# A change to a kernel

A Trainium2 kernel in raw Bass. Each change is traced through the code before it is run; then its result is given, and at the end why.

## The inputs

From the reference program:

~~~python
D_MODEL = 1024
BATCH = 1
SEQ = 512
DEPTH = 2
A_HEADS = 16
A_KV_HEADS = 4
A_HEAD_DIM = 64
A_REP = A_HEADS // A_KV_HEADS
IDX_HEADS = 8
IDX_DIM = 64
IDX_TOPK_MAX = 256
Q_BLOCK = 128
A_Q = A_HEADS * A_HEAD_DIM
A_KV = A_KV_HEADS * A_HEAD_DIM
A_IN = A_Q + 2 * A_KV + IDX_HEADS * IDX_DIM + IDX_DIM + IDX_HEADS
A_SPLITS = (A_Q, A_Q + A_KV, A_Q + 2 * A_KV, A_Q + 2 * A_KV + IDX_HEADS * IDX_DIM,
            A_Q + 2 * A_KV + IDX_HEADS * IDX_DIM + IDX_DIM)
B_HEADS = 4
B_DK = D_MODEL // 2 // B_HEADS
B_DV = D_MODEL // B_HEADS
B_GATE_RANK = 16
B_GATE_TAU = 16.0
B_CHUNK = 64
B_QK = B_HEADS * B_DK
B_V = B_HEADS * B_DV
B_IN = 2 * B_QK + 2 * B_V + B_GATE_RANK
B_SPLITS = (B_QK, 2 * B_QK, 2 * B_QK + B_V, 2 * B_QK + 2 * B_V)
D_FF = 4 * D_MODEL
ROPE_THETA = 500000.0
ROT_DIM = A_HEAD_DIM // 4
LN_EPS = 1e-5
RMS_EPS = 1e-6
DN_ALPHA = (2 * DEPTH) ** 0.25
DN_BETA = (8 * DEPTH) ** -0.25
N_A_LAYERS = (DEPTH + 1) // 2
N_B_LAYERS = DEPTH // 2
DEPTH_2 = 1
def setup_inputs(seed=0):
    out = dict(first_inputs(seed))
    for name, value in second_inputs(seed + 1).items():
        if name != "x":
            out[name + "_2"] = value
    return out
def setup_inputs(seed=0):
    import zlib
    import numpy as np
    out = dict(_drawn_inputs(seed))
    spreads = {}
    factors = {'b_b_a': 5.668,
     'b_g_norm': 8.0,
     'norm_mix_g_2': 8.0,
     'q_norm_g_2': 8.0,
     'k_norm_g_2': 8.0,
     'conv_b_2': 200.0,
     'mlstm_norm_g_2': 31.79,
     'norm_ffn_g_2': 11.503,
     'final_norm_g_2': 22.954}
    for name, (base, spread) in spreads.items():
        noise = np.random.default_rng([zlib.crc32(name.encode()), seed]).standard_normal(out[name].shape)
        drawn = base * np.exp(spread * noise) if base else spread * noise
        out[name] = jnp.asarray(drawn.astype(out[name].dtype))
    for name, factor in factors.items():
        out[name] = (out[name] * factor).astype(out[name].dtype)
    return out
~~~

## The kernel

This version passes the check below. Parts that the changes do not touch are left out, as marked.

~~~python
from contextlib import ExitStack
import numpy as np
import concourse.bass as bass
from concourse import mybir
F = mybir.dt.float32
R = mybir.dt.float32r
I32 = mybir.dt.int32
U8 = mybir.dt.uint8
ALU = mybir.AluOpType
ACT = mybir.ActivationFunctionType
AX = mybir.AxisListType.X
P = 128
T = 4
SEQ = 512
# ... lines 15 to 23 left out
C_ID, C_CB, C_CBT, C_ONE, C_INV, C_RC, C_RS = 0, 128, 256, 384, 512, 520, 776
C_END = 1032
def constants():
# ... lines 27 to 33 left out
    inv = np.float32(10000.0) ** (-np.arange(0, 32, 2, dtype=np.float32) / np.float32(32))
# ... lines 35 to 48 left out
        self.sem, self.n, self.value = sem, 0, {}
    def up(self, *names):
        self.n += 1
        for name in names:
            self.value[name] = self.n
        return self.sem, 1
    def at(self, name):
        return self.sem, self.value.get(name, 0)
# ... lines 57 to 63 left out
    def wait_ge(self, sem, value):
        if value > self.seen.get(sem.name, 0):
            self.seen[sem.name] = value
            self.engine.wait_ge(sem, value)
class Count:
    def wait_ge(self, sem, value):
        return self
    def then_inc(self, sem, by):
        return self
# ... lines 73 to 77 left out
class Banks:
    def __init__(self):
        self.of, self.read = {}, {}
        self.restart()
    def restart(self):
        self.order, self.user, self.before = list(range(8)), [None] * 8, {}
    def take(self, name, hold=False):
        b = self.order.pop(0)
        if not hold:
            self.order.append(b)
        self.before[name], self.user[b], self.of[name] = self.user[b], name, b
        return b
    def drop(self, name):
        self.order.append(self.of[name])
    def free(self, name, sem):
        return self.read.get(self.before[name], (sem, 0))
# ... lines 94 to 104 left out
    def take(self, prepare, look=1):
        i = self.used
        while i in self.ada_of:
            i += 1
        self.used = i + 1
        self.reach(prepare, look)
        return i
# ... lines 112 to 226 left out
def program(nc, x, positions, a_w_in, a_w_o, b_w_in, b_w_a2, b_b_a, b_g_norm, b_w_o, ln_mix_g, ln_mix_b,
# ... lines 228 to 231 left out
    with ctx:
        def sb(name, shape, dt=F):
            return ctx.enter_context(nc.sbuf_tensor(name, shape, dt))
        def sem(name):
            return ctx.enter_context(nc.semaphore(name))
        h = sb("h", [P, T, D])
        xh = sb("xh", [P, 8, SEQ], R)
        xl = sb("xl", [P, 8, SEQ], R)
# ... lines 240 to 242 left out
        with nc.sbuf_tensor("rz", [P, T, 1024], F) as rz:
            pass
        uh = sb("uh", [P, 2, 4, SEQ], R)
        with nc.sbuf_tensor("pl", [P, 8, SEQ], F) as pl:
            pass
        ul = sb("ul", [P, 2, 4, SEQ], R)
        C = sb("C", [P, C_END])
# ... lines 250 to 259 left out
        rot = sb("rot", [P, 2, T, 16])
        iw = sb("iw", [P, T, 8])
        m8 = sb("m8", [P, 8])
        att = sb("att", [P, 3, 16, T])
# ... lines 264 to 272 left out
        with nc.sbuf_tensor("A", [P, 13344], F) as A:
# ... lines 274 to 279 left out
        bank = [ctx.enter_context(nc.psum_tensor(f"bank{i}", [P, 512], F)) for i in range(8)]
        sums = nc.dram_tensor("sums", (8, 2, T, P), F, kind="Internal").ap()
        s_gemm = Signal(sem("s_gemm"))
        s_turn = Signal(sem("s_turn"))
        s_mm = Signal(sem("s_mm"))
        s_high = Signal(sem("s_high"))
        s_xhigh = Signal(sem("s_xhigh"))
        s_act = Signal(sem("s_act"))
        s_low = Signal(sem("s_low"))
        s_xlow = Signal(sem("s_xlow"))
        s_xhalf = Signal(sem("s_xhalf"))
        s_row = Signal(sem("s_row"))
        s_step = Signal(sem("s_step"))
        s_plow = Signal(sem("s_plow"))
        s_pool = Signal(sem("s_pool"))
        s_raw = [sem(f"s_raw{i}") for i in range(NRAW)]
        s_h = [sem(f"s_h{t}") for t in range(T)]
        s_in = sem("s_in")
        s_ident = sem("s_ident")
# ... lines 299 to 305 stand in the diff
        banks = Banks()
        chunks, slot_of, ada_of, mixed, core2 = weight_plan(a_w_in, a_w_o, b_w_in, b_w_o, mlp_w_up, mlp_w_down, w_ada_2, w_in_2, w_out_2,
                                            w_gate_2, w_up_2, w_down_2)
        slots = [(wh[:, 0], wl[:, 0]), (wh[:, 1], wl[:, 1]), (wh2, wl2), (wh3, wl3), (wal[:, 0], wal[:, 1])]
# ... lines 310 to 321 left out
        ident = C[:, C_ID:C_ID + P]
# ... lines 323 to 340 left out
        small_loads = [(posi[:, :], posn), (A[:, 12288:13312], lmask), (col(0, 80), cols[:, 0:80]), (col(256, 64), cols[:, 80:144]),
                       (GNC, cols[:, 192:200]), (MNC, cols[:, 200:204]), (BADA, cols[:, 144:192]),
                       (GB, gate_b_2[0].partition_broadcast(P))]
# ... lines 344 to 358 left out
        cosd, sind = rot[:, 0, :, :], rot[:, 1, :, :]
        qT = A[:, 0:4096].rearrange("p (j s) -> p j s", j=8)
# ... lines 361 to 365 left out
        tmp = A[:, 9216:11264].rearrange("p (t n) -> p t n", t=T)
# ... lines 367 to 369 left out
        picked = gb[:, 1024:1536]
        rel = [A[:, 11264 + 512 * i:11776 + 512 * i] for i in range(4)]
        def by_pool(i):
# ... lines 373 to 379 stand in the diff
        gk_ = A[:, 2048:4096].rearrange("p (h s) -> p h s", h=4)
        gv = A[:, 4096:8192].rearrange("p (t n) -> p t n", t=T)
        bb = A[:, 8192:10240].rearrange("p (h s) -> p h s", h=4)
# ... lines 383 to 407 left out
        PB2 = [rawf[:, 4096 + 512 * i:4608 + 512 * i] for i in range(3)] + [pl[:, 3]]
# ... lines 409 to 423 left out
        def tensor_program(pe):
# ... lines 425 to 433 left out
            def turn(key, src, nt, ready):
                for j in range(nt):
                    b = banks.take((key, j))
                    w.wait_ge(*banks.free((key, j), s_act.sem))
# ... lines 438 to 440 left out
                    step.then_inc(*s_turn.up((key, j)))
            def gemm_tok(key, n, x_key, ticks=0, last_ticks=None, after=None, before=None, x_ready=None):
# ... lines 443 to 445 left out
                while k0 < 8:
# ... lines 447 to 452 left out
                    for t in range(T):
# ... lines 454 to 457 left out
                        if k0 == 0:
                            w.wait_ge(*banks.free((key, t), s_act.sem))
                        for k in range(nk):
# ... lines 461 to 463 left out
                            w.wait_ge(*s_xlow.at(x_ready(t, kk) if x_ready else (x_key, kk)))
# ... lines 465 to 478 left out
            def gemm_T(key, x_key, ticks=0, at_end=None):
# ... lines 480 to 484 left out
                for j in range(max(1, ncol // P)):
                    o = bank[banks.take((key, j))][0:n, :]
                    w.wait_ge(*banks.free((key, j), s_act.sem))
                    c = slice(j * P, j * P + n)
                    for k in range(8):
                        w.wait_ge(*s_xlow.at((x_key, k)))
# ... lines 491 to 500 left out
            def panel_row(key, hi, lo, k0, ready, nk, first, i, t):
                for c in range(2):
                    H, L = parts(i[c])[0:2]
                    if first:
                        banks.take((key, t, c))
                        w.wait_ge(*banks.free((key, t, c), s_act.sem))
# ... lines 507 to 524 left out
            def turn_row(key, t, src, ready):
                for q in range(4):
                    name = (key, t // 2, q)
                    if t % 2 == 0:
                        banks.take(name, True)
                        w.wait_ge(*banks.free(name, s_act.sem))
# ... lines 531 to 551 left out
            def cross(row_key, hi, lo, k0, k_ready, nk, first, x_key, groups, src, ready):
# ... lines 553 to 565 left out
                for p in range(2):
                    cols = slice(256 * p, 256 * p + 256)
                    for key, i in taken if p == 0 else taken[2:] + taken[:2]:
                        H, L, nk_, ncol = parts(i)
                        n, nj = min(P, ncol), max(1, ncol // P)
                        if p == 0:
                            w.wait_ge(*low_of(i))
                            for j in range(nj):
                                banks.take((key, j), True)
                                w.wait_ge(*banks.free((key, j), s_act.sem))
                        for k in range(8):
                            w.wait_ge(*s_xlow.at((x_key, p, k)))
# ... lines 578 to 590 left out
            def first_half(key, hi, lo, ready, look=1):
# ... lines 592 to 594 left out
                for c in range(2):
# ... lines 596 to 598 left out
                    for t in range(T):
                        o = bank[banks.of[key, t, c]][:, :]
                        w.wait_ge(*banks.free((key, t, c), s_act.sem))
# ... lines 602 to 608 left out
            def first_by_pairs(key, x_key, src, ready):
                i = [cur.take(skip), cur.take(skip, 2)]
                for p in range(2):
                    for c in range(2):
                        H, L, nk, ncol = parts(i[c])
                        w.wait_ge(*low_of(i[c]))
                        for t in (2 * p, 2 * p + 1):
                            b = banks.take((key, t, c), True)
                            w.wait_ge(*banks.free((key, t, c), s_act.sem))
                            for k in range(nk):
                                w.wait_ge(*s_xlow.at((x_key, p, k)))
# ... lines 620 to 627 left out
            def ada_sum():
                while cur.owed:
                    r = cur.owed.pop()
                    b = banks.take(("ada", r))
                    w.wait_ge(*banks.free(("ada", r), s_act.sem))
# ... lines 633 to 637 left out
            def ada_turn():
                while summed:
                    r = summed.pop()
                    b = banks.take(("adaT", r))
                    w.wait_ge(*banks.free(("adaT", r), s_act.sem))
# ... lines 643 to 645 left out
                    step.then_inc(*s_turn.up(("adaT", r)))
            def down(key, n, nf, last=False, look=1):
# ... lines 648 to 650 left out
                else:
                    for c in range(2):
# ... lines 653 to 655 left out
                        w.wait_ge(*s_xlow.at((key, "u", n)))
                        for t in range(T):
                            name = ((key, "down", n), t, c)
                            o = bank[banks.take(name)][:, :]
                            w.wait_ge(*banks.free(name, s_act.sem))
# ... lines 661 to 667 left out
                s_gemm.mark((key, "u read", n))
# ... lines 669 to 674 left out
            def attend(key, bufs, PTs, qv, kv_, vv_, nheads, grp, causal, q_ready):
                N = nheads * T // 2
# ... lines 677 to 679 left out
                def scores(u):
# ... lines 681 to 684 left out
                    for i in (2 * u, 2 * u + 1):
                        w.wait_ge(*banks.free((key, "s", i), s_act.sem))
# ... lines 687 to 693 left out
                def turn_p(i):
                    n = width(i // 2 % T)
                    b = banks.take((key, "p", i))
                    w.wait_ge(*banks.free((key, "p", i), s_act.sem))
                    if key == "A":
                        w.wait_ge(*s_act.at((key, "exp", i)))
                    else:
                        w.wait_ge(*(s_pool if by_pool(i) else s_step).at((key, "norm", i)))
                    for kb in range(n // P):
                        step = pe.transpose(bank[b][:, kb * P:(kb + 1) * P], bufs[i % NB][:, kb * P:(kb + 1) * P], ident)
                    step.then_inc(*s_turn.up((key, "p", i)))
                def outs(j, g):
                    if g == 0:
                        banks.take((key, "o", j), True)
                        w.wait_ge(*banks.free((key, "o", j), s_act.sem))
# ... lines 709 to 715 left out
                        for p in range(2):
                            step = pe.matmul(o[64 * p:64 * p + 64, c], vv_(kb, (2 * j + p) // grp), PTs[p][:, kb, c],
                                             start=kb == 0, stop=kb == last)
# ... lines 719 to 724 stand in the diff
                        scores(u)
                    g = u - lag
# ... lines 727 to 732 stand in the diff
                    yield
            def warm(n):
                b = banks.take(("warm", n))
                w.wait_ge(*banks.free(("warm", n), s_act.sem))
                w.wait_ge(s_ident, 16)
                for _ in range(n):
                    step = pe.transpose(bank[b][:, 0:P], ident, ident)
                step.then_inc(*s_turn.up(("warm", n)))
                banks.read["warm", n] = s_turn.at(("warm", n))
# ... lines 742 to 753 left out
            w.wait_ge(*banks.free("ikT", s_act.sem))
            w.wait_ge(*s_act.at(("ik", 0)))
            for t in range(T):
                step = pe.transpose(bank[b][:, t * 72:(t + 1) * 72], ikf[:, t * P:(t + 1) * P], ident[0:72, 0:72])
            step.then_inc(*s_turn.up("ikT"))
            turn("iqT", tmp, 4, s_step.at("rot iq"))
            turn("ikT2", kd1, 1, s_step.at("rot ik"))
            for t in range(1, T):
                n = P * (t + 1)
                for hh in range(8):
                    half = slice(64 * (hh % 2), 64 * (hh % 2) + 64)
                    b = banks.take(("index", t, hh))
                    w.wait_ge(*banks.free(("index", t, hh), s_act.sem))
# ... lines 767 to 774 left out
            jobs.append(later("kT", kd, s_pool.at("rot k")))
            gemm_tok(("q", 0), 512, "x", 2)
            jobs.append(later(("qT", 0), tmp, s_pool.at("rot q")))
            def a_ready(hd):
                return [s_act.at((("qT", hd // 8), 3)), s_act.at(("kT", 3)), s_act.at(("kv", T - 1))]
            heads = attend("A", PB1, PT1, qT, kT, lambda kb, g: vt[:, kb, g * 64:g * 64 + 64], 16, 4, True, a_ready)
            gemm_tok(("q", 1), 512, "x", 2, after=lambda t: t and next(heads))
            assert not jobs
            for n, _ in enumerate(heads):
                if n == 1:
                    turn(("qT", 1), tmp, 4, s_pool.at("rot q1"))
# ... lines 786 to 793 left out
            for q in range(4):
                b = banks.take(("zz", q))
                w.wait_ge(*banks.free(("zz", q), s_act.sem))
# ... lines 797 to 801 left out
            def levels():
                for i in range(len(UNITS) + 4):
                    if 0 <= i - 3 < len(UNITS):
# ... lines 805 to 807 left out
                        w.wait_ge(*banks.free(("lv", i - 3), s_act.sem))
# ... lines 809 to 819 left out
            def decays(c):
                yield from idle(2)
                b = banks.take(("kdT", c))
                w.wait_ge(*banks.free(("kdT", c), s_act.sem))
# ... lines 824 to 826 left out
                step.then_inc(*s_turn.up(("kdT", c)))
            def chunks_of_gla():
# ... lines 829 to 832 left out
                for c in range(4):
                    QE, KD, AT = wb[c % 2], wb[2 + c % 2], ATs[c]
                    for f in range(2):
                        if c < 3:
                            b = banks.take(("st", c, f), True)
                            w.wait_ge(*banks.free(("st", c, f), s_act.sem))
# ... lines 839 to 845 left out
                        w.wait_ge(*banks.free(("go", c, f), s_act.sem))
# ... lines 847 to 1057 left out
        def scalar_program(act):
# ... lines 1059 to 1061 left out
            def high(i):
# ... lines 1063 to 1065 left out
                if i == 0:
                    w.wait_ge(s_first, 16)
                    act.activation(wh[:, 0, 0:n // 2], raw[:, 0, 0:n // 2], ACT.Copy).then_inc(*s_high.up("first"))
                    w.wait_ge(*landed(i))
                    act.activation(wh[:, 0, n // 2:n], raw[:, 0, n // 2:n], ACT.Copy).then_inc(*s_high.up(i))
# ... lines 1071 to 1074 left out
                if lent.get(i) == "o1":
                    w.wait_ge(*s_mm.at(("A", "o", 7, 1)))
                    if slot_of[i] == 3:
                        w.wait_ge(*s_xlow.at(("A", "o", 7)))
                elif lent.get(i) == "o2":
                    w.wait_ge(*s_turn.at(("y", "row", T - 1)))
                elif lent.get(i) == "o3":
                    w.wait_ge(*s_turn.at(("ymT", 3)))
                act.activation(slots[slot_of[i]][0][:, 0:n], raw[:, i % NRAW, 0:n], ACT.Copy).then_inc(*s_high.up(i))
            def turned_to(key, nt, dst):
                for j in range(nt):
                    w.wait_ge(*s_turn.at((key, j)))
                    act.activation(dst[:, j, :], bank[banks.of[key, j]][:, :], ACT.Copy).then_inc(*s_act.up((key, j)))
# ... lines 1088 to 1129 left out
            def scaled(dst, ps, gain, shift, k, signal, name):
                if shift is None:
                    act.activation(dst, ps, ACT.Copy, scale=gain[:, k:k + 1]).then_inc(*signal.up(name))
                else:
                    act.activation(dst, ps, ACT.Identity, bias=shift[:, k:k + 1], scale=gain[:, k:k + 1]).then_inc(*signal.up(name))
            def half(x_key, p, gain, shift):
                for k in range(8):
                    name, n = ((x_key, p, k // 2), 2) if p < 2 else ((x_key, "alone", p, k // 4), 4)
                    m = SEQ // n
                    w.wait_ge(*s_turn.at(name))
                    ps = bank[banks.of[name]][:, (k % n) * m:(k % n) * m + m]
                    if k > 3:
                        w.wait_ge(*s_xlow.at((x_key, p, k - 4)))
                    elif p:
                        w.wait_ge(*s_xlow.at((x_key, 0 if p < 3 else 2, k + 4)))
# ... lines 1145 to 1147 left out
                    else:
                        scaled(xh[:, k, span(p)], ps, gain, shift, k, s_xhigh, (x_key, p, k))
# ... lines 1150 to 1169 left out
            def copy_to(name, dst, ps, scale=1.0):
                act.activation(dst, ps, ACT.Copy, scale=scale).then_inc(*s_act.up(name))
                banks.read[name] = s_act.at(name)
            def rms_sum(key, t, junk, x_key=None):
                w.wait_ge(*s_row.at((key, "h", t)))
                w.wait_ge(*s_act.now())
                if x_key and t > 1:
                    w.wait_ge(*s_turn.at((x_key, "row", t - 2)))
                act.activation(junk, h[:, t, :], ACT.Square, accum_out=ssq[:, t, 0:1]).then_inc(*s_act.up((key, "sq", t)))
            def rms_row(key, t, dst):
                w.wait_ge(*s_row.at((key, "root", t)))
                w.wait_ge(*s_act.at((key, "sq", t)))
                act.activation(dst(t), h[:, t, :], ACT.Copy, scale=ln_rs[:, t:t + 1]).then_inc(*s_act.up((dst_name[key], t)))
            def mlp(key, look):
                def evict(j, ps, n, q):
                    i = 2 * q + j
                    if n:
                        w.wait_ge(*s_xlow.at((key, "u4", n - 1, i)))
                    act.activation(rb[:, i, :], ps, ACT.Relu).then_inc(*s_act.up((key, "relu", n, i)))
                    banks.read[(key, "up", n, q), j] = s_act.at((key, "relu", n, i))
                    w.wait_ge(*s_step.at((key, "square", n, i)))
                    if n > 1:
                        w.wait_ge(*s_gemm.at((key, "u read", n - 2)))
                    act.activation(uh[:, n % 2, i, :], rb[:, i, :], ACT.Copy).then_inc(*s_xhigh.up((key, "u", n, i)))
# ... lines 1194 to 1202 left out
                        ada_copy()
            def ada_copy():
                while cur.owed:
# ... lines 1206 to 1217 stand in the diff
                            hd = 2 * j + i % 2
                            pb = bufs[i % NB][:, 0:P * (t + 1) if causal else SEQ]
                            w.wait_ge(*s_step.at((key, "max", i)))
                            act.activation(pb, pb, ACT.Exp, bias=nmx[:, hd, t:t + 1], scale=-1.0,
                                           accum_out=sm[:, hd, t:t + 1]).then_inc(*s_act.up((key, "exp", i)))
                    g = u - lag
                    if 0 <= g < N:
                        j, t = g // T, g % T
                        n = P * (t + 1) if causal else SEQ
                        w.wait_ge(*s_turn.at((key, "p", 2 * g)))
                        if j:
                            w.wait_ge(*s_mm.at((key, "o", j - 1, t // 2)))
# ... lines 1230 to 1241 stand in the diff
                    name = ("x", "alone", t, q)
                    w.wait_ge(*s_turn.at(name))
                    act.activation(xh[:, 4 * q:4 * q + 4, t * P:(t + 1) * P], bank[banks.of.get(name, 0)][:, :].rearrange("p (k s) -> p k s", k=4),
                                   ACT.Copy).then_inc(*s_xhigh.up(("x", t, q)))
# ... lines 1246 to 1252 left out
            gemm_tok("iq", 512, lambda t, ps: copy_to(("iq", t), tmp[:, t, :], ps))
            gemm_T("ik", lambda j, ps: copy_to(("ik", 0), ikf, ps))
            pi = bank[banks.of["ikT"] if "ikT" in banks.of else 0][:, 0:72 * T].rearrange("p (t n) -> p t n", t=T)
            w.wait_ge(*s_turn.at("ikT"))
            for q in range(2):
                act.activation(kd1[:, :, q * 64:(q + 1) * 64], pi[:, :, 0:64], ACT.Copy).then_inc(*s_act.up())
            copy_to("ikT", iw[:, :, :], pi[:, :, 64:72], 8.0 ** -0.5)
# ... lines 1260 to 1262 left out
            for t in range(1, T):
                n = P * (t + 1)
                for hh in range(8):
# ... lines 1266 to 1270 left out
                    banks.read["index", t, hh] = s_act.at(("index", t, hh))
                    n_rel += 1
            def evict_kv(t, ps):
# ... lines 1274 to 1276 left out
                for q in range(2):
                    act.activation(kv_[:, :, q, :], pk, ACT.Copy).then_inc(*s_act.up())
                copy_to(("kv", t), vt[:, t, :], ps[:, 256:512])
            def later(key, nt, dst):
                yield from idle(3)
                turned_to(key, nt, dst)
            gemm_tok("kv", 512, evict_kv, 3)
            jobs.append(later("kT", 4, kT))
# ... lines 1285 to 1292 stand in the diff
            for n, _ in enumerate(heads):
                if n == 1:
                    turned_to(("qT", 1), 4, qT[:, 4:8, :])
            first_half(3)
# ... lines 1297 to 1300 left out
            copy_to(("al", 0), alow, bank[banks.of["al", 0]][0:16, :])
            def evict_qk(n, j):
                i = 2 * n + j
                w.wait_ge(*s_gemm.at((("qk", n), j)))
                copy_to((("qk", n), j), gq[:, i, :] if i < 4 else gk_[:, i - 4, :], bank[banks.of[("qk", n), j]][:, :],
# ... lines 1306 to 1321 left out
            def levels():
                for i in range(len(UNITS) + 4):
                    if i < len(UNITS) and UNITS[i][1] < 7:
                        w.wait_ge(*s_pool.at(("lv", i)))
# ... lines 1326 to 1332 left out
            def decays(c):
# ... lines 1334 to 1346 left out
                w.wait_ge(*s_turn.at(("kdT", c)))
                copy_to(("kdT", c), KD, bank[banks.of.get(("kdT", c), 0)][:, :].rearrange("p (h s) -> p h s", h=4))
# ... lines 1349 to 1419 left out
            def gates(d):
                p = slice(32 * d, 32 * d + 4)
                w.wait_ge(*s_turn.at(("gi", d)))
                w.wait_ge(*(s_act.at(("kT2", 1)) if d == 0 else s_turn.at(("gc", 0))))
                act.activation(A[p, 0:512], bank[banks.of.get(("gi", d), 0)][0:4, :], ACT.Copy).then_inc(*s_act.up(("gi", d)))
                banks.read["gi", d] = s_act.at(("gi", d))
                w.wait_ge(*s_turn.at(("gf", d)))
# ... lines 1427 to 1429 left out
                w.wait_ge(*s_turn.at(("gc", d)))
                act.activation(acol[:, d, :, :], bank[b][:, 0:16].rearrange("p (t h) -> p t h", t=T), ACT.Copy).then_inc(*s_act.up(("acol", d)))
# ... lines 1432 to 1434 left out
            def small_jobs():
# ... lines 1436 to 1443 left out
                w.wait_ge(*s_turn.at(("qT2", 3)))
# ... lines 1445 to 1604 left out
        def vector_program(dve):
# ... lines 1606 to 1679 left out
            def split(x_key, p, k):
# ... lines 1681 to 1685 left out
                else:
                    w.wait_ge(*s_xhigh.at((x_key, p, k)))
                dve.tensor_tensor(xl[:, k, span(p)], m, X.bitcast(F), ALU.subtract).then_inc(*s_xlow.up((x_key, p, k), (x_key, k)))
# ... lines 1689 to 1727 left out
            def affine(x_key, e, n_gb):
                t, q = AFF[e]
                w.wait_ge(s_gb, 16 * n_gb)
                w.wait_ge(*s_turn.at((x_key, t // 2, 3)))
# ... lines 1732 to 1774 left out
            def ada_sum():
                while summed:
                    r = summed.pop()
                    w.wait_ge(*s_turn.at(("adaT", r)))
                    sums = bank[banks.of.get(("adaT", r), 0)][:, :].rearrange("p (j g r) -> p g j r", j=4, g=4)
                    for q in range(2):
                        m, bc = (v.rearrange("p (g j) -> p g j", j=4)
                                 for v in (mod_cols[2 * r + q], BADA[:, 16 * r + 8 * q:16 * r + 8 * q + 8]))
                        dve.tensor_tensor(m, sums[:, 2 * q:2 * q + 2, :, 0], bc, ALU.add).then_inc(*s_step.up(("mod", r)))
                    banks.read["adaT", r] = s_step.at(("mod", r))
            def add_down(key, n):
                def evict(t, c, ps, name):
# ... lines 1787 to 1789 left out
                    banks.read[name] = s_row.at(name)
                return evict
            def mlp(key, x_key, n_gb, look):
                def evict_up(j, n, q):
# ... lines 1794 to 1797 left out
                    w.wait_ge(*s_xhigh.at((key, "u", n, i)))
                    dve.tensor_tensor(ul[:, n % 2, i, :], r, uh[:, n % 2, i, :].bitcast(F), ALU.subtract).then_inc(
                        *s_xlow.up((key, "u4", n, i), (key, "u", n)))
                def evict_first(t, c, ps, name):
# ... lines 1802 to 1804 left out
                    banks.read[name] = s_row.at(name)
# ... lines 1806 to 1834 left out
                dve.tensor_tensor(view[:, :, :, 0:16], ta, tb, ALU.add).then_inc(*s_step.up(name))
            def attend(key, bufs, PTs, nheads, causal, emit, pt1_ready):
                N = nheads * T // 2
                NB = len(bufs)
# ... lines 1839 to 1845 stand in the diff
                        for i in (2 * u, 2 * u + 1):
                            hd = 2 * j + i % 2
                            b = banks.of[key, "s", i]
                            pb, nm = bufs[i % NB][:, 0:n], nmx[:, hd, t:t + 1]
                            w.wait_ge(*s_mm.at((key, "s", i)))
                            if i >= NB:
                                w.wait_ge(*s_turn.at((key, "p", i - NB)))
# ... lines 1853 to 1860 left out
                            banks.read[key, "s", i] = s_step.at((key, "max", i))
                    g = u - 1
                    if key == "A":
                        if 0 <= g < N and g % T == T - 1:
                            j = g // T
                            w.wait_ge(*s_act.at((key, "exp", 2 * g + 1)))
                            dve.reciprocal(rc[:, 2 * j:2 * j + 2, :], sm[:, 2 * j:2 * j + 2, :]).then_inc(*s_step.up((key, "rc", j)))
                    elif 0 <= g < N:
                        j, t = g // T, g % T
                        for i in (2 * g, 2 * g + 1):
                            hd = 2 * j + i % 2
                            w.wait_ge(*s_act.at((key, "exp", i)))
                            dve.reciprocal(rc[:, hd, t:t + 1], sm[:, hd, t:t + 1]).then_inc(*s_step.up((key, "rc", i)))
                            if not by_pool(i):
                                pb = bufs[i % NB][:, 0:P * (t + 1) if causal else SEQ]
                                w.wait_ge(*s_step.at((key, "rc", i)))
                                dve.tensor_scalar(pb, pb, rc[:, hd, t:t + 1], None, ALU.mult).then_inc(*s_step.up((key, "norm", i)))
                    g = u - lag
                    if 0 <= g < N:
# ... lines 1880 to 1882 left out
                        w.wait_ge(*s_turn.at((key, "p", i)))
# ... lines 1884 to 1891 left out
                        banks.read[key, "p", i] = s_step.at((key, "pt", i))
                    g = u - lag - 2
                    if key == "B" and 0 <= g < N and g % T == T - 1:
                        j = g // T
# ... lines 1896 to 1912 stand in the diff
            for t in range(T):
                for q in range(2):
                    name, c = ("x", "alone", t, q), slice(t * P, (t + 1) * P)
                    w.wait_ge(*s_xhigh.at(("x", t, q)))
                    dve.tensor_tensor(xl[:, 4 * q:4 * q + 4, c], bank[banks.of.get(name, 0)][:, :].rearrange("p (k s) -> p k s", k=4),
                                      xh[:, 4 * q:4 * q + 4, c].bitcast(F), ALU.subtract).then_inc(
                                          *s_xlow.up(("x", t, q), *([("x", k) for k in range(4 * q, 4 * q + 4)] if t == T - 1 else [])))
                    banks.read[name] = s_xlow.at(("x", t, q))
# ... lines 1921 to 1932 left out
            dve.tensor_scalar(nn, nn, MAGIC, None, ALU.subtract).then_inc(*s_step.up())
# ... lines 1934 to 1946 left out
            dve.tensor_scalar(sind[:, :, 0:8], sind[:, :, 8:16], -1.0, None, ALU.mult).then_inc(*s_step.up("rot"))
# ... lines 1948 to 1955 left out
            rotary("rot iq", tmp.rearrange("p t (g k) -> p t g k", k=64), 8)
            gemm_T("ik")
            w.wait_ge(*s_act.at("ikT"))
            w.wait_ge(*s_step.at("rot iq"))
            rotary("rot ik", kd1.rearrange("p t (g k) -> p t g k", k=64), 2)
# ... lines 1961 to 1977 left out
            def top_k():
                for t in range(1, T):
# ... lines 1980 to 1990 left out
                        if t == T - 1 and r in (11, 13, 15):
                            next(heads)
                        yield
# ... lines 1994 to 2000 stand in the diff
            gemm_tok(("q", 0), None, 2)
            gemm_tok(("q", 1), None, 2)
            assert not jobs
# ... lines 2004 to 2009 left out
            for q in range(4):
                w.wait_ge(*s_mm.at(("zz", q)))
                dve.tensor_scalar(zz[:, q, :], bank[banks.of["zz", q]][:, :], BA[:, q:q + 1], None, ALU.add).then_inc(*s_step.up(("zz", q)))
                banks.read["zz", q] = s_step.at(("zz", q))
# ... lines 2014 to 2021 left out
            dve.scalar_tensor_tensor(zz, zz, 0.0, z2, ALU.min, ALU.subtract).then_inc(*s_step.up())
# ... lines 2023 to 2066 left out
            def decays(c):
# ... lines 2068 to 2073 left out
                if c < 3:
                    dve.tensor_tensor(KD, bl.broadcast_to([P, 4, P]), bb[:, :, cs], ALU.subtract).then_inc(*s_step.up(("kdiff", c)))
# ... lines 2076 to 2139 left out
            def normed_row(t):
                hv = h[:, t, :]
                w.wait_ge(s_gb, 16 * G_M2)
                dve.scalar_tensor_tensor(hv, hv, mv[:, t, 0:1], gb[:, 0:D], ALU.subtract, ALU.mult).then_inc(*s_row.up())
# ... lines 2144 to 2351 left out
                dve.tensor_tensor(ul[:, 0, j, :], ps, uh[:, 0, j, :].bitcast(F), ALU.subtract).then_inc(*s_xlow.up(("B", "o", j)))
# ... lines 2353 to 2371 left out
            for j in range(4):
                w.wait_ge(*s_xhigh.at(("ymT", j)))
                dve.scalar_tensor_tensor(ul[:, 1, j, :], bank[banks.of["ymT", j]][:, :], MNC[:, j:j + 1], uh[:, 1, j, :].bitcast(F),
                                         ALU.mult, ALU.subtract).then_inc(*s_xlow.up(("ymT", j)))
# ... lines 2376 to 2445 left out
            for n in range(len(FG) + 1):
                if n < len(FG):
                    for q in range(FG[n][1] // 2):
                        def evict_up(j):
# ... lines 2450 to 2454 left out
                            w.wait_ge(*s_xhigh.at(("m3", "u", nu, j)))
                            dve.tensor_tensor(ul[:, n % 2, i, :], gx, uh[:, n % 2, i, :].bitcast(F), ALU.subtract).then_inc(
# ... lines 2457 to 2476 left out
        def gpsimd_program(pool):
            w = Waits(pool)
            def rotary(name, view, nh):
                ta = pl[:, 0, 0:nh * 16 * T].rearrange("p (t g k) -> p t g k", t=T, k=16)
                tb = pl[:, 1, 0:nh * 16 * T].rearrange("p (t g k) -> p t g k", t=T, k=16)
                cv = cosd.unsqueeze(2).broadcast_to([P, T, nh, 16])
                sv = sind.unsqueeze(2).broadcast_to([P, T, nh, 16])
                pool.tensor_tensor(ta, view[:, :, :, 0:16], cv, ALU.mult).then_inc(*s_pool.up())
                pool.tensor_tensor(tb[:, :, :, 0:8], view[:, :, :, 8:16], sv[:, :, :, 0:8], ALU.mult).then_inc(*s_pool.up())
                pool.tensor_tensor(tb[:, :, :, 8:16], view[:, :, :, 0:8], sv[:, :, :, 8:16], ALU.mult).then_inc(*s_pool.up())
                w.wait_ge(*s_pool.now())
                pool.tensor_tensor(view[:, :, :, 0:16], ta, tb, ALU.add).then_inc(*s_pool.up(name))
            def attend(key, bufs, nheads, causal):
                NB = len(bufs)
                rc = att[:, 2, 0:nheads, :]
                for i in range(nheads * T):
# ... lines 2493 to 2496 left out
                    w.wait_ge(*s_step.at((key, "rc", i)))
                    pool.tensor_scalar(pb, pb, rc[:, hd, t:t + 1], None, ALU.mult).then_inc(*s_pool.up((key, "norm", i)))
            def load_two(g_, b_):
                pool.dma_start(gb[:, 0:D], g_.partition_broadcast(P)).then_inc(s_gb, 16)
                pool.dma_start(gb[:, D:2 * D], b_.partition_broadcast(P)).then_inc(s_gb, 16)
            def low(i):
# ... lines 2503 to 2506 left out
                pool.tensor_tensor(L[:, 0:n], raw[:, i % NRAW, 0:n], H[:, 0:n].bitcast(F), ALU.subtract).then_inc(*s_plow.up(i))
            low(5)
            w.wait_ge(*s_act.at(("kv", T - 1)))
            w.wait_ge(*s_step.at("rot ik"))
            rotary("rot k", kd.rearrange("p t (g k) -> p t g k", k=64), 8)
# ... lines 2512 to 2514 left out
            w.wait_ge(*s_pool.at("rot k"))
            rotary("rot q", tmp.rearrange("p t (g k) -> p t g k", k=64), 8)
            low(8)
            low(9)
# ... lines 2519 to 2524 stand in the diff
            load_two(ln_mlp_g[0], ln_mlp_b[0])
            w.wait_ge(*s_gemm.at((("m1", "down", 7), T - 1, 1)))
            pool.dma_start(wa2, b_w_a2[0]).then_inc(s_gb, 16)
            for i, (c, n) in enumerate(UNITS):
# ... lines 2529 to 2538 left out
                pool.tensor_tensor(w_[:, :, :, 1, :], bv[:, :, :, 1, :], ref, ALU.subtract).then_inc(*s_pool.up())
                pool.tensor_tensor(w_[:, :, :, 0, :], ref, bv[:, :, :, 0, :], ALU.subtract).then_inc(*s_pool.up(("lv", i)))
# ... lines 2541 to 2547 left out
            pool.dma_start(gqn, q_norm_g_2[0].partition_broadcast(P)).then_inc(s_gb, 16)
            pool.dma_start(gkn, k_norm_g_2[0].partition_broadcast(P)).then_inc(s_gb, 16)
            attend("B", PB2, 8, False)
            w.wait_ge(*s_step.at(("ym", T - 1)))
            pool.dma_start(fg, final_norm_g_2.partition_broadcast(P)).then_inc(s_gb, 16)
        def sync_program(sp):
            w = Waits(sp)
            def fetch(i):
                src, nk, ncol = chunks[i]
                dst = raw[:, i % NRAW, 0:nk * ncol].rearrange("p (k n) -> p k n", k=nk)
                if i == 0:
                    sp.dma_start(dst[:, 0:nk // 2], src[:, 0:nk // 2]).then_inc(s_first, 16)
                    sp.dma_start(dst[:, nk // 2:], src[:, nk // 2:]).then_inc(s_raw[0], 16)
# ... lines 2561 to 2576 stand in the diff
                if t == 0:
                    fetch(0)
            fetch(1)
            for dst, src in small_loads:
                sp.dma_start(dst, src).then_inc(s_in, 16)
# ... lines 2582 to 2592 left out
            for t in range(T):
                w.wait_ge(*s_row.at(("out", t)))
                sp.dma_start(out[0, t * P:(t + 1) * P, :], facc[:, t, :]).then_inc(s_out, 16)
            sp.wait_ge(s_out, 16 * T)
# ... lines 2597 to 2646 left out
~~~

## The check

Each version is built for the chip and then run in the instruction-level simulator with its race detector on. The run must end, and the outputs must be finite and agree with the reference within bounds. A version can fail by a data race, a semaphore race, a deadlock, NaN or inf, wrong values, a read of memory that it has not written, or a refusal by the build. The simulator fills memory that was never written with NaN and refuses most reads of bytes that still belong to an earlier tile.

## Change 1, to the kernel above

~~~diff
--- before.py
+++ after.py
@@ -299,7 +299,7 @@
         s_first = sem("s_first")
         s_gb = sem("s_gb")
         s_sums = sem("s_sums")
-        s_inv = sem("s_inv")
+        s_inv = [sem(f"s_inv{i}") for i in range(3)]
         s_out = sem("s_out")
         signals = [s_gemm, s_turn, s_mm, s_high, s_xhigh, s_act, s_low, s_xlow, s_xhalf, s_row, s_step, s_plow, s_pool]
         G_WA2, G_M2, G_QK, G_FIN = 5, 9, 11, 12
@@ -373,7 +373,8 @@
             return i % 2 == 0
         PB1 = [rz[:, i // 2, 512 * (i % 2):512 * (i % 2) + 512] for i in range(8)]
         LAG = 2
-        ob, inv = [tmp[:, 0], tmp[:, 1]], [tmp[:, 2], tmp[:, 3]]
+        inv = [tmp[:, i] for i in range(3)]
+        rows_inv = [tmp[0:8, 3, P * i:P * i + P] for i in range(4)]
         PT1 = [kd, gb[:, :].rearrange("p (t n) -> p t n", t=T)]
         wa2 = A[0:16, 2048:2560]
         gq = A[:, 0:2048].rearrange("p (h s) -> p h s", h=4)
@@ -719,6 +720,12 @@
                     step.then_inc(*s_mm.up((key, "o", j, g)))
                     if g:
                         banks.drop((key, "o", j))
+                def turn_inverses(j):
+                    b = banks.take((key, "rcT", j))
+                    w.wait_ge(*banks.free((key, "rcT", j), s_act.sem))
+                    w.wait_ge(*s_step.at((key, "rc", j)))
+                    pe.transpose(bank[b][0:8, 0:P], att[:, 2, 2 * j:2 * j + 2, :].rearrange("p g t -> p (g t)"),
+                                 ident).then_inc(*s_turn.up((key, "rcT", j)))
                 lag = LAG
                 for u in range(N + lag + 3):
                     if u < N:
@@ -727,6 +734,8 @@
                     if 0 <= g < N:
                         turn_p(2 * g)
                         turn_p(2 * g + 1)
+                        if key == "A" and g % T == T - 1:
+                            turn_inverses(g // T)
                     g = u - lag - 2
                     if 0 <= g < N and g % 2:
                         outs(g // T, g % T // 2)
@@ -1206,12 +1215,15 @@
                     r = cur.owed.pop()
                     w.wait_ge(*s_mm.at(("ada", r)))
                     copy_to(("ada", r), ada_rows, bank[banks.of["ada", r]][:, :])
+            def divided(j):
+                w.wait_ge(*s_pool.at(("A", "div", j)))
+                act.activation(xh[:, j, :], pl[:, j], ACT.Copy).then_inc(*s_xhigh.up(("A", "o", j)))
             def attend(key, bufs, PTs, nheads, causal, emit, pt1_ready):
                 N = nheads * T // 2
                 NB = len(bufs)
                 nmx, sm = att[:, 0, 0:nheads, :], att[:, 1, 0:nheads, :]
                 lag = LAG
-                for u in range(N + lag + (5 if key == "A" else 3)):
+                for u in range(N + lag + (9 if key == "A" else 3)):
                     if u < N:
                         j, t = u // T, u % T
                         for i in (2 * u, 2 * u + 1):
@@ -1230,12 +1242,14 @@
                         copy_to((key, "pt", 2 * g), PTs[0][:, 0:n // P, t * P:(t + 1) * P],
                                 bank[banks.of[key, "p", 2 * g]][:, 0:n].rearrange("p (k q) -> p k q", q=P))
                         banks.read[key, "p", 2 * g] = s_act.at((key, "pt", 2 * g))
-                    g = u - lag - (3 if key == "A" else 2)
+                    g = u - lag - 2
                     if 0 <= g < N and g % T == T - 1:
                         j = g // T
-                        if key == "B":
-                            w.wait_ge(*s_mm.at((key, "o", j, 1)))
+                        w.wait_ge(*s_mm.at((key, "o", j, 1)))
                         emit(j, bank[banks.of[key, "o", j]][:, :])
+                    g = u - lag - 7
+                    if key == "A" and 0 <= g < N and g % T == T - 1:
+                        divided(g // T)
                     yield
             for t in range(T):
                 for q in range(2):
@@ -1285,8 +1299,9 @@
             gemm_tok(("q", 0), 512, lambda t, ps: copy_to((("q", 0), t), tmp[:, t, :], ps), 2)
             jobs.append(later(("qT", 0), 4, qT[:, 0:4, :]))
             def emit_a(j, ps):
-                w.wait_ge(*s_step.at(("A", "ob", j)))
-                act.activation(xh[:, j, :], ob[j % 2], ACT.Copy).then_inc(*s_xhigh.up(("A", "o", j)))
+                w.wait_ge(*s_pool.at("rot q1"))
+                copy_to(("A", "un", j), pl[:, j], ps)
+                banks.read["A", "o", j] = s_act.at(("A", "un", j))
             heads = attend("A", PB1, PT1, 16, True, emit_a, ())
             gemm_tok(("q", 1), 512, lambda t, ps: copy_to((("q", 1), t), tmp[:, t, :], ps), 2, after=lambda t: t and next(heads))
             assert not jobs
@@ -1839,7 +1854,7 @@
                 w.wait_ge(*s_step.now())
                 nmx, sm, rc = (att[:, q, 0:nheads, :] for q in range(3))
                 lag = LAG
-                for u in range(N + lag + (5 if key == "A" else 3)):
+                for u in range(N + lag + (9 if key == "A" else 3)):
                     if u < N:
                         j, t = u // T, u % T
                         n = P * (t + 1) if causal else SEQ
@@ -1896,17 +1911,18 @@
                         w.wait_ge(*s_xhigh.at((key, "o", j)))
                         emit(j, bank[banks.of[key, "o", j]][:, :])
                         banks.read[key, "o", j] = s_xlow.at((key, "o", j))
-                    g = u - lag - 3
+                    g = u - lag - 1
                     if key == "A" and 0 <= g < N and g % T == T - 1:
                         j = g // T
                         w.wait_ge(*s_turn.at((("qT", 1), 3)))
-                        w.wait_ge(*s_mm.at((key, "o", j, 1)))
-                        w.wait_ge(s_inv, 32 * (j + 1))
-                        dve.tensor_tensor(ob[j % 2], bank[banks.of[key, "o", j]][:, :], inv[j % 2], ALU.mult).then_inc(
-                            *s_step.up((key, "ob", j)))
-                        banks.read[key, "o", j] = s_step.at((key, "ob", j))
-                    if key == "A" and 0 <= g - 1 < N and (g - 1) % T == T - 1:
-                        j = (g - 1) // T
+                        w.wait_ge(*s_turn.at((key, "rcT", j)))
+                        if j > 3:
+                            w.wait_ge(s_sums, 16 * (j - 3))
+                        dve.tensor_copy(rows_inv[j % 4], bank[banks.of[key, "rcT", j]][0:8, 0:P]).then_inc(*s_step.up((key, "inv", j)))
+                        banks.read[key, "rcT", j] = s_step.at((key, "inv", j))
+                    g = u - lag - 8
+                    if key == "A" and 0 <= g < N and g % T == T - 1:
+                        j = g // T
                         w.wait_ge(*s_xhigh.at((key, "o", j)))
                         emit(j)
                     yield
@@ -1994,7 +2010,7 @@
                     w.wait_ge(*s_step.at(("replaced", t, 15)))
                     dve.tensor_scalar(s_, w_, -1e38, -BIG, ALU.is_gt, ALU.mult).then_inc(*s_step.up(("bias", t)))
             def emit_a(j):
-                dve.tensor_tensor(xl[:, j, :], ob[j % 2], xh[:, j, :].bitcast(F), ALU.subtract).then_inc(*s_xlow.up(("A", "o", j)))
+                dve.tensor_tensor(xl[:, j, :], pl[:, j], xh[:, j, :].bitcast(F), ALU.subtract).then_inc(*s_xlow.up(("A", "o", j)))
             heads = attend("A", PB1, PT1, 16, True, emit_a, ())
             jobs.append(top_k())
             gemm_tok("kv", None, 3)
@@ -2519,6 +2535,10 @@
             w.wait_ge(*s_act.at((("q", 1), T - 1)))
             w.wait_ge(*s_pool.at("rot q"))
             rotary("rot q1", tmp.rearrange("p t (g k) -> p t g k", k=64), 8)
+            for j in range(8):
+                w.wait_ge(*s_act.at(("A", "un", j)))
+                w.wait_ge(s_inv[j % 3], 32 * (j // 3 + 1))
+                pool.tensor_tensor(pl[:, j], pl[:, j], inv[j % 3], ALU.mult).then_inc(*s_pool.up(("A", "div", j)))
             w.wait_ge(*s_mm.at(("A", "o", 7, 1)))
             load_two(ln_mix_g[0], ln_mix_b[0])
             w.wait_ge(*s_row.at(("x1", "h", T - 1)))
@@ -2561,16 +2581,13 @@
                     return
                 sp.dma_start(dst, src).then_inc(s_raw[i % NRAW], 16)
             def spread(j):
-                w.wait_ge(*s_step.at(("A", "rc", j)))
-                sp.dma_start(sums[j].rearrange("g t q -> q g t"), att[:, 2, 2 * j:2 * j + 2, :],
-                             allow_slow_non_contiguous=True).then_inc(s_sums, 16)
+                w.wait_ge(*s_step.at(("A", "inv", j)))
+                sp.dma_start(sums[j].rearrange("g t q -> (g t) q"), rows_inv[j % 4]).then_inc(s_sums, 16)
                 w.wait_ge(s_sums, 16 * (j + 1))
-                if j > 1:
-                    w.wait_ge(*s_step.at(("A", "ob", j - 2)))
-                else:
-                    w.wait_ge(*s_turn.at((("qT", 1), 3)))
+                if j > 2:
+                    w.wait_ge(*s_pool.at(("A", "div", j - 3)))
                 for p in range(2):
-                    sp.dma_start(inv[j % 2][64 * p:64 * p + 64, :], sums[j, p].rearrange("t q -> (t q)").partition_broadcast(64)).then_inc(s_inv, 16)
+                    sp.dma_start(inv[j % 3][64 * p:64 * p + 64, :], sums[j, p].rearrange("t q -> (t q)").partition_broadcast(64)).then_inc(s_inv[j % 3], 16)
             sp.dma_start(ident, cst[:, C_ID:C_ID + P]).then_inc(s_ident, 16)
             for t in range(T):
                 sp.dma_start(h[:, t, :], x[0, t * P:(t + 1) * P, :]).then_inc(s_h[t], 16)
~~~

### Trace

1. Hunks in order.
   - `s_inv` becomes three semaphores.
   - `ob` goes; `inv` is three rows of `tmp` (0 to 2); `rows_inv` is four [8,128] blocks in row 3.
   - Tensor gains `turn_inverses(j)`, taking a bank `(key,"rcT",j)`.
   - Scalar gains `divided`, 9 tail trips, and a PSUM-to-`pl[:, j]` copy named `("A","un",j)`.
   - Vector copies rcT to `rows_inv`, drops the `ob` multiply, and reads `pl[:, j]` in `emit_a`.
   - Pool multiplies `pl[:, j]` by `inv[j % 3]`.
   - Sync's `spread` stores `rows_inv` and loads `inv`.

2. Operands of the new transpose. `att[:, 2, 2*j:2*j+2, :]` is [128, 2, 4], contiguous, so "p (g t)" gives [128, 8]. Output is `bank[b][0:8, 0:P]`, fp32, 128 columns, inside one bank. Row 4g+t, column q holds the inverse for head 2j+g, token 128t+q. `sums[j]` viewed "(g t) q" is [8,128], matching. The reload takes `sums[j, p]` as 512 values into partitions 64p to 64p+63, the partitions `outs` gives head 2j+p. Layout holds. Pool touches only SBUF operands, so the Trainium skill's PSUM rule that GpSimd cannot reach PSUM is kept; Vector does the evacuation in fp32.

3. Does rc exist before the transpose? Vector computes rc j at u-1 = 4j+3, so u = 4j+4, as s_step `("A","rc",j)`. Tensor runs `turn_inverses` at u = 4j+5 after waiting that name. For j=0 these are u=4 and u=5; for j=7, u=32 and u=33, inside the tensor loop of 37 trips. Closed.

4. Loop ends. N=32, lag=2, so 43 trips, u to 42. Vector inv copy: u = 4j+6, last 34. Scalar un: u = 4j+7, last 35. Scalar divided: u = 4j+12, last 40. Vector emit: u = 4j+13, last 41. Every j is served.

5. Does the extra bank take close a cycle? At u=4j+5 takes are s, s, p, p, rcT, then o held. The order then has 7 entries with rcT's last. It returns on the seventh take: four at u=4j+6, then s, s, p at 4j+7. That p waits on `banks.read[key,"rcT",j]`, Vector at 4j+6, which needs no tensor work past 4j+6. The rcT take itself follows a user about eight takes back, from trip u-1, whose reader sits in trip u-1. No cycle here.

6. Bank of o. It is dropped at the end of u=4j+7 and reused eight takes on, at the end of 4j+9. Its reader is now Scalar's `("A","un",j)` at 4j+7, after `s_mm.at((key,"o",j,1))`. `banks.read["A","o",j]` names that tick. Tensor at 4j+7 needs exp and pt from Scalar trips up to 4j+6 only. Closed.

7. Does Scalar stall early on `s_pool.at("rot q1")`? The first such wait is at u=7. Three `next(heads)` calls cover u=0..2, and the loop's n=1 is u=4, where Scalar already evicts qT1 that tensor turned after rot q1. The tick is met before u=7. Pool's `low(8)` and `low(9)` precede rot q1 as before.

8. Reuse of `tmp`. Tensor reads tmp for qT1. Vector's copy into `rows_inv` waits `s_turn.at((("qT",1),3))`; spread waits `("A","inv",j)`, so the inv loads into tmp rows 0 to 2 are behind it too. The removed explicit turn wait in spread is replaced transitively.

9. `rows_inv` reuse. At j=4 Vector waits s_sums >= 16, the store of j=0; at j=7, 64, the store of j=3. Sync waits 16(j+1) before any further store, so no two stores share the semaphore in flight. The Trainium skill's DMA page warns that two DMAs in flight on one semaphore can fill a count; the waits here exclude it.

10. `inv` and `s_inv`. For j=0,1,2 Pool waits 32 on semaphores 0,1,2. For j=3, sync waits `("A","div",0)` before reloading inv[0], and Pool waits 64; j=7 uses semaphore 1 with 96. Both loads of a pair must reach full count for 32 more, and the next pair starts only after the reader. Unique meeting point, no semaphore race.

11. Deadlock through sync. Chain for j: inv (Vector 4j+6), spread, div (Pool), divided (Scalar 4j+12). Div also waits un at 4j+7. Spread j waits div j-3, whose inputs are older. Spread's place among fetches is left out; the old demand for its result was Vector at 4j+8, so the new demand is later, while its own input moves from 4j+4 to 4j+6. Two trips later at the start, four later at the need: no printed line closes a loop.

12. `xh[:, j]`: Scalar writes after div j, which follows mm o j; all q1 reads precede the heads' outputs. Vector's xl waits `("A","o",j)` on s_xhigh and only reads pl, as Scalar does. Pool's in-place multiply precedes both. Closed.

13. Weights lent into this area: `high` with "o1" in slot 3 waits `s_xlow.at(("A","o",7))`, which follows div 7 and hence the last inv read. Rows_inv stores ended before that too. Pool's `load_two` into gb still follows mm o 7.

14. Who else owns `pl`? Pool's rotary scratch is pl[:, 0:2], ended by "rot q1", which un waits for. The rz buffers are separate from pl. ul shares pl's bytes; the next ul writes printed are Vector's, after its own emits. Whether the top-k bias or a lent slot sits in pl rows 2 to 7 depends on definitions left out; no printed line places anything there during attention A.

15. Weighing. Riskiest new access is Scalar's write of pl[:, 0] over rotary scratch; `w.wait_ge(*s_pool.at("rot q1"))` orders it. Values, banks and semaphore counts agree on every trip traced. The remaining doubt is an unseen tenant of pl. The forecast is a pass.

Verdict before the run: it passes the check (chance of passing: 76 in 100).

### Result

The version passed the check. It also gave the right result on a Trainium2 chip.

## Why change 1 passed

A near version failed with a semaphore race:

~~~text
SemaphoreRace: SP (I-16218) increments semaphore 125:s_inv from 32 to 48 and is not ordered after Pool (I-16012)'s wait for it >= 32, which can be met by SP (I-16213) (incremented it to 16), SP (I-16214) (incremented it to 32) and also by SP (I-16214) (incremented it to 32) and this update: on hardware the wait may pass after either.
~~~

From that version to this one:

~~~diff
--- before.py
+++ after.py
@@ -300,5 +300,5 @@
         s_gb = sem("s_gb")
         s_sums = sem("s_sums")
-        s_inv = sem("s_inv")
+        s_inv = [sem(f"s_inv{i}") for i in range(3)]
         s_out = sem("s_out")
         signals = [s_gemm, s_turn, s_mm, s_high, s_xhigh, s_act, s_low, s_xlow, s_xhalf, s_row, s_step, s_plow, s_pool]
@@ -2538,5 +2538,5 @@
             for j in range(8):
                 w.wait_ge(*s_act.at(("A", "un", j)))
-                w.wait_ge(s_inv, 32 * (j + 1))
+                w.wait_ge(s_inv[j % 3], 32 * (j // 3 + 1))
                 pool.tensor_tensor(pl[:, j], pl[:, j], inv[j % 3], ALU.mult).then_inc(*s_pool.up(("A", "div", j)))
             w.wait_ge(*s_mm.at(("A", "o", 7, 1)))
@@ -2588,5 +2588,5 @@
                     w.wait_ge(*s_pool.at(("A", "div", j - 3)))
                 for p in range(2):
-                    sp.dma_start(inv[j % 3][64 * p:64 * p + 64, :], sums[j, p].rearrange("t q -> (t q)").partition_broadcast(64)).then_inc(s_inv, 16)
+                    sp.dma_start(inv[j % 3][64 * p:64 * p + 64, :], sums[j, p].rearrange("t q -> (t q)").partition_broadcast(64)).then_inc(s_inv[j % 3], 16)
             sp.dma_start(ident, cst[:, C_ID:C_ID + P]).then_inc(s_ident, 16)
             for t in range(T):
~~~

The place that could most easily have broken is the count telling Pool that `inv[j % 3]` has landed. `spread(j)` waits for a division only when `j > 2`, so the loads for j=1 can be in flight while Pool still waits for those of j=0.

With one `s_inv`, Pool's first wait was for 32. The message says that wait can be met by SP's increments to 16 and 32, or also with the update from 32 to 48, which nothing orders after it or after both of those increments. I-16218 is likely the first load of j=1. The Trainium skill's DMA page gives the chip's side: increments come from several engines, so a later DMA's early ones can fill an earlier DMA's count. It asks for one semaphore per in-flight slot.

`w.wait_ge(s_inv[j % 3], 32 * (j // 3 + 1))` does that. Semaphore 0 receives 32 from j=0. Its next increment is for j=3, behind `w.wait_ge(*s_pool.at(("A", "div", j - 3)))`, and div 0 comes after Pool's wait. The same holds up to j=7 on semaphore 1, at 96.

The kernel before the change also used one `s_inv`, with Vector as waiter and `ob` j-2 as guard. What ordered j=1's loads there is not traced here.

The trace in hindsight. The forecast was right. Step 10 decided it: per-slot counts of 32, 64 and 96, with each slot's next pair behind the division that used it. It did not spell out that the loads of j=1 and j=2 have no such guard, nor an order after the earlier pair's increments, which is why one shared semaphore fails.

Step 6 is false in "reused eight takes on, at the end of 4j+9": for j up to 5 the eighth take is the second `turn_p` of trip 4j+9, and the rcT and o takes follow it. From u=32 on, `if u < N` stops the two score takes, so for j=6 and j=7 the count of step 6 does not hold, nor does that of step 5 for j=7. The read marks still cover these banks.

Steps 11, 13 and 14 rested on left-out lines: the place of `spread` among the fetches, the layout of the lent slots, and possible tenants of `pl`. The pass shows no fault from any of them in this version.

To carry over. When a change moves the consumer of multi-buffered DMA loads to another engine, check for each load whether its increments are ordered after the consumer's wait on an earlier load, or after the increments which that wait counts. If they are ordered after neither, each buffer in flight needs its own semaphore, or the load needs a wait or an explicit drain that gives such an order, or the consumer's wait must count all the increments in flight, and the reload must be ordered after the buffer's last reader.
